# A change to a kernel

A Trainium2 kernel in raw Bass. Each change is traced through the code before it is run; then its result is given, and at the end why.

## The inputs

From the reference program:

~~~python
D_MODEL = 1024
BATCH = 1
SEQ = 256
DEPTH = 2
D_MIX = 2 * D_MODEL
SSD_WIDTH = D_MIX // 2
SSD_HEAD_DIM = 64
SSD_HEADS = SSD_WIDTH // SSD_HEAD_DIM
SSD_GROUPS = 2
SSD_STATE = 64
SSD_CONV = 4
SSD_CHUNK = 128
D_XBC = SSD_WIDTH + 2 * SSD_GROUPS * SSD_STATE
D_SSD_IN = SSD_WIDTH + D_XBC + SSD_HEADS
MLSTM_WIDTH = D_MIX // 4
MLSTM_HEAD_DIM = 128
MLSTM_HEADS = MLSTM_WIDTH // MLSTM_HEAD_DIM
MLSTM_CONV = 4
MLSTM_CHUNK = 128
D_MLSTM_IN = 2 * MLSTM_WIDTH + 2 * MLSTM_HEADS
RWKV_WIDTH = D_MIX // 4
RWKV_HEAD_DIM = 64
RWKV_HEADS = RWKV_WIDTH // RWKV_HEAD_DIM
RWKV_DECAY_RANK = 64
RWKV_AAA_RANK = 64
RWKV_GATE_RANK = 128
D_RWKV_IN = 3 * RWKV_WIDTH + RWKV_DECAY_RANK + RWKV_AAA_RANK + RWKV_GATE_RANK
D_IN = D_SSD_IN + D_MLSTM_IN + D_RWKV_IN
D_FF = 2816
FFN_HALF = 0.5
EPS = 1e-6
RWKV_GN_EPS = 64e-5
_first_inputs = first_inputs
_narrow_inputs = first_inputs
CTX_LEN = 256
GRID_W = 64
N_MIXERS = 2
FFN_DIM = 2816
N_FOURIER_GROUPS = 4
RET_HEADS = 4
N_MOD = 9
def setup_inputs(seed=0):
    out = dict(first_inputs(seed))
    for name, value in second_inputs(seed + 1).items():
        if name != "x":
            out[name + "_2"] = value
    return out
def setup_inputs(seed=0):
    import zlib
    import numpy as np
    out = dict(_drawn_inputs(seed))
    spreads = {}
    factors = {'ctx_2': 7.327,
     'c_ctx_2': 6.366,
     'ada_b_2': 8.0,
     'norm_g_2': 8.0,
     'final_g_2': 7.871,
     'four_b_2': 64.0,
     'ret_decay_2': 7.111}
    for name, (base, spread) in spreads.items():
        noise = np.random.default_rng([zlib.crc32(name.encode()), seed]).standard_normal(out[name].shape)
        drawn = base * np.exp(spread * noise) if base else spread * noise
        out[name] = jnp.asarray(drawn.astype(out[name].dtype))
    for name, factor in factors.items():
        out[name] = (out[name] * factor).astype(out[name].dtype)
    return out
~~~

## The kernel

This version passes the check below. Parts that the changes do not touch are left out, as marked.

~~~python
from contextlib import ExitStack
import numpy as np
import concourse.bass as bass
from concourse import mybir
F32 = mybir.dt.float32
F32R = mybir.dt.float32r
ALU = mybir.AluOpType
ACT = mybir.ActivationFunctionType
AX = mybir.AxisListType.X
P = 128
DECAY = float(np.exp(-0.5))
COLS1 = [("n1", 8), ("nm", 8), ("n2", 8), ("cw", 56), ("cb", 14), ("sn", 8), ("mn", 4), ("mu", 14),
# ... lines 13 to 26 left out
    def mark(self, *key):
        line = self.line
        line.n += 1
        if line.counting:
            line.at[(self.who, *key)] = line.at[(self.who, "end")] = line.n
        return line.sem, 1
# ... lines 33 to 40 left out
    def mark(self):
        return self.sem, 16
# ... lines 43 to 49 left out
        self.eng, self.chained, self.seen, self.before = eng or Counting(), chained, {}, None
        self.counting = eng is None
    def wait_ge(self, sem, n):
        if n > self.seen.get(sem.name, 0):
            self.seen[sem.name] = n
            if not self.counting:
                self.eng.wait_ge(sem, n)
# ... lines 57 to 60 left out
    def mark(self, part, *key):
        inc = part.mark(*key)
        self.before = part.line.sem, part.line.n
        return inc
# ... lines 65 to 70 left out
def bc(a, n):
    return a.unsqueeze(1).broadcast_to([a.shape[0], n, a.shape[1]])
# ... lines 73 to 80 left out
def half(c):
    return slice((c % 2) * 256, (c % 2) * 256 + 256)
# ... lines 83 to 94 left out
class Core:
    def __init__(self, nc, A, ctx):
        self.nc, self.A, self.ctx = nc, A, ctx
# ... lines 98 to 107 left out
        self.mask2 = m.take("mask2", 2, 128)
# ... lines 109 to 117 left out
        self.ps = [ctx.enter_context(nc.psum_tensor(f"ps{i}", [P, 512], F32)) for i in range(8)]
# ... lines 119 to 143 left out
    def area(self, his=2):
        return Map(self.nc, self.free + (8192 if his == 3 else 0))
    def col(self, l, name, i=0, n=1):
        at = l * NCOL1
        for nm, w in COLS1:
            if nm == name:
                break
            at += w
        return self.cols[:, at + i:at + i + n]
    def plan(self):
        phase, used, turn, count = {}, [], {}, [0] * RAW
        self.tiles, self.weights, self.phase = [], [], []
        places = 5
        for pos, name in enumerate(self.order):
# ... lines 158 to 161 left out
            places = s.places or places
# ... lines 163 to 180 left out
        for w, (s, n, r, width, pos) in enumerate(self.weights):
# ... lines 182 to 186 left out
            else:
                his = s.his_first if n == 0 and s.his_first else s.his
# ... lines 189 to 223 left out
        before = self.hislot[w][1]
# ... lines 225 to 234 left out
        for src, width, s, _, i, _, before in self.tiles:
# ... lines 236 to 247 left out
    def run(self, name, e, split=None):
        going = {}
        for pos, which in enumerate(self.order):
            s = self.stages[which]
            if which not in going:
                going[which] = {"pe": s.tensor, "ac": s.scalar, "dv": s.vector, "po": s.gpsimd}[name](e)
            for w in self.early[pos] if split else ():
                split(e, w)
            next(going[which], None)
            for w in self.late[pos] if split else ():
                split(e, w)
class Stage:
    phases, his, places, since, tail, spare, his_first, near, hold = 1, 0, 0, (), 1, None, 0, 5, {}
    def __init__(self, K, kind, who, after=()):
        self.K, self.after, self.tiles, self.mine, self.last_of = K, after, {}, [], {}
        self.pe, self.ac, self.dv, self.po = (Part(K.line(kind, e), who) for e in ("pe", "act", "dve", "pool"))
# ... lines 264 to 278 left out
class Setup(Stage):
    phases = 2
# ... lines 281 to 284 left out
        K, A = self.K, self.K.A
# ... lines 286 to 295 left out
        K, A = self.K, self.K.A
# ... lines 297 to 314 left out
class Ada(Stage):
    phases = 2 * 2 * 18 * 2 + 1
# ... lines 317 to 324 left out
        K, acc = self.K, self.K.acc
# ... lines 326 to 348 left out
        K, l, c = self.K, t // 18, 4 * (t % 18)
# ... lines 350 to 354 left out
        K = self.K
# ... lines 356 to 378 left out
class Norm(Stage):
    def __init__(self, K, who, before, rows, hs, xs, o, scale, bias=None, mod=None, turn=None):
        super().__init__(K, "norm", who)
        self.before, self.rows, self.hs, self.scale, self.bias, self.mod = before, rows, hs, scale, bias, mod
        self.xs, self.o = xs, o
        n = len(rows)
        self.turn, self.phases = turn or list(range(n)), n + 1
# ... lines 386 to 399 left out
        K = self.K
# ... lines 401 to 442 left out
    def scaled_act(self, a, t):
        a.wait_ge(*self.po["r", t])
        a().activation(self.xs[:, t, 512:1024], self.rows[t][:, 512:1024], ACT.Copy,
                       scale=self.r[:, t:t + 1]).then_inc(*a.mark(self.ac, "xs", t))
# ... lines 447 to 475 left out
        K, at = self.K, 8 * (3 * j + 1)
# ... lines 477 to 493 left out
        self.l, self.j, self.rows, self.phases, self.half = l, j, 2 * n, 2 * n + 1, half
        self.gb, self.dg, self.bank = gb, dg, bank
    def vector(self, v):
        K = self.K
# ... lines 498 to 557 left out
class Ffn(Stage):
# ... lines 559 to 561 left out
        self.his, self.places = (3, 8) if nt == 2 else (2, 7)
        self.rot, self.hf, self.tail, self.loads = rot, hf, nt, ()
        ph, j, n = 0, 0, 0
        self.groups, self.hold = [], {}
# ... lines 566 to 581 left out
        self.phases = ph + nt - 1
    def pair(self, k, j):
        ps = self.K.ps
# ... lines 585 to 595 left out
        K, nt, N, hs, hf = self.K, self.nt, 128 * self.nt, self.norm.hs, self.hf
# ... lines 597 to 652 left out
    def scalar(self, a):
# ... lines 654 to 658 left out
        for k, count in enumerate(self.parts):
            for j in range(count):
# ... lines 661 to 669 left out
                a().activation(self.hf[0][:, j, 0:N], s, ACT.Copy).then_inc(*a.mark(self.ac, "hi", J))
# ... lines 671 to 703 left out
class RowNorm(Stage):
    phases = 2
    def __init__(self, K, who, before, gain, junk, src, result=None, ctx=None):
        super().__init__(K, "rows", who)
        self.before, self.gain, self.junk, self.src, self.result, self.ctx = before, gain, junk, src, result, ctx
        self.loaded, self.stored = Loads(K.sem(who + "_gain"), 2 if ctx is not None else 1), Loads(K.sem(who + "_out"), 4)
        self.ms, self.r = K.st[:, 12:16].rearrange("p (t h) -> p t h", h=2), K.st[:, 48:50]
    def load(self, a):
        a().dma_start(self.gain, self.src.unsqueeze(0).broadcast_to([P, 1024])).then_inc(*self.loaded.mark())
        if self.ctx is not None:
            a().dma_start(self.ctx, self.K.A["ctx_2"].rearrange("o (t p) d -> p (o t) d",
                                                                p=P)).then_inc(*self.loaded.mark())
# ... lines 716 to 718 left out
        K = self.K
# ... lines 720 to 734 left out
        K = self.K
# ... lines 736 to 755 left out
class Mixer:
    def __init__(self, K, l):
# ... lines 758 to 760 left out
        self.small, self.xm = m.take(who + "small", 1024), m.take(who + "xm", 4, 256)
# ... lines 762 to 767 left out
        self.xc, self.dg = far.take(who + "xc", 14, 256), far.take(who + "dg", 2, 24)
# ... lines 769 to 779 left out
        prep = rwkv.over("prep")
        self.us = prep.take("us", 14, 256)
        self.sgw, self.ab, self.cwb, *self.t = (prep.take(n, 4, 256) for n in ("sgw", "ab", "cwb", "t0", "t1", "t2", "t3"))
        self.GH, self.nT = rwkv.take("GH", 16, 2, 128), rwkv.take("nT", 16, 128)
# ... lines 784 to 787 left out
        self.AB = yf[:, 0:2048].rearrange("p (u w n) -> p u w n", u=8, w=2)
        self.NN = yf[:, 2048:2816].rearrange("p (c h n) -> p c h n", c=3, h=4)
        self.S = scan.take("S", 4, 4, 64)
# ... lines 791 to 795 left out
        rest = Map(K.nc, first + 28672).over(who + "rest")
# ... lines 797 to 818 left out
class ProjRw(Stage):
    his, his_first, phases, places = 2, 3, 7, 5
    def __init__(self, K, l, M, norm):
        super().__init__(K, "prw", f"prw{l}")
        self.l, self.M, self.norm = l, M, norm
# ... lines 824 to 833 left out
        A, l, small = self.K.A, self.l, self.M.small
# ... lines 835 to 838 left out
    def scalar(self, a):
        K = self.K
        self.enter(a)
        a.wait_ge(*self.dv["nmu"])
        for q in range(7):
# ... lines 844 to 846 left out
            for m in range(2):
                i = 2 * q + m
                a().activation(self.M.us[:, i, :], K.ps[q % 4][:, m * 256:(m + 1) * 256], ACT.Copy,
                               scale=K.st[:, 300 + i:301 + i]).then_inc(*a.mark(self.ac, "us", i))
            yield
    def vector(self, v):
        K, us = self.K, self.M.us
# ... lines 854 to 864 left out
class Prep(Stage):
    phases = 8
    def __init__(self, K, l, M, proj):
        super().__init__(K, "prep", f"prep{l}", [proj])
        self.l, self.M = l, M
# ... lines 870 to 876 left out
        K, M, ps = self.K, self.M, self.K.ps
        t1, A, D = M.t[1], self.ac, self.dv
# ... lines 879 to 917 left out
        M, (q, T), b = self.M, divmod(n, 2), self.K.ps[n % 4]
        return (M.KBV[:, T * 8:T * 8 + 8, 0:64], v64(b)) if q == 1 else (self.turns[q][0][:, T, :], b[:, :])
    def turn_act(self, a, n):
        o, i = self.turned(n)
        a.wait_ge(*self.pe["turn", n])
        a().activation(o, i, ACT.Copy).then_inc(*a.mark(self.ac, "turn", n))
# ... lines 924 to 927 left out
    def scalar(self, a):
        K, M, l, ps = self.K, self.M, self.l, self.K.ps
# ... lines 930 to 936 left out
        for c in range(4):
            a.wait_ge(*self.pe["w", c | 1])
            a().activation(M.sgw[:, c, :], ps[c // 2][:, half(c)], ACT.Sigmoid,
                           bias=K.col(l, "w0", c)).then_inc(*a.mark(self.ac, "w", c))
        yield
        for c in range(4):
            a.wait_ge(*self.pe["a", c | 1])
            a().activation(M.ab[:, c, :], ps[2 + c // 2][:, half(c)], ACT.Sigmoid,
                           bias=K.col(l, "a0", c)).then_inc(*a.mark(self.ac, "a", c))
# ... lines 946 to 949 left out
        a().activation(M.sgw, M.sgw, ACT.Exp, scale=-DECAY).then_inc(*a.mark(self.ac, "before"))
# ... lines 951 to 953 left out
        a().activation(t2, M.cwb, ACT.Exp, scale=DECAY).then_inc(*a.mark(self.ac, "grow"))
        a.wait_ge(*self.pe["rk", 3])
        a.wait_ge(*self.dv["d4"])
        a().activation(t3, M.be, ACT.Exp, scale=DECAY).then_inc(*a.mark(self.ac, "rest"))
        a().activation(M.Wc.rearrange("p c a -> p (c a)").unsqueeze(2), cw4[:, :, 63:64], ACT.Exp,
                       scale=-DECAY).then_inc(*a.mark(self.ac, "Wc"))
        a().activation(M.cwb, M.cwb, ACT.Exp, scale=-DECAY).then_inc(*a.mark(self.ac, "fall"))
# ... lines 961 to 964 left out
    def vector(self, v):
        K, M, l, ps = self.K, self.M, self.l, self.K.ps
# ... lines 967 to 970 left out
        D = self.dv
        self.enter(v)
        for c in range(4):
            v().tensor_scalar(t0[:, c, :], k_[:, c, :], K.col(l, "kk", c), None, ALU.mult).then_inc(*v.mark(D, "kk", c))
# ... lines 975 to 1008 left out
        v.wait_ge(*self.ac["rest"])
# ... lines 1010 to 1020 left out
        self.turn_dve(v, 5)
        yield
# ... lines 1023 to 1029 stand in the diff
    def tensor(self, p):
        K, M, ps = self.K, self.M, self.K.ps
        E, D, A, G = self.pe, self.dv, self.ac, self.po
        self.enter(p)
        for T in range(2):
            tok = slice(T * 128, T * 128 + 128)
            for h in range(8):
                c, j = divmod(h, 2)
# ... lines 1038 to 1052 stand in the diff
            yield
            for L in range(5):
                for j in range(2):
# ... lines 1056 to 1058 left out
                        x = mm(p, ps[j][:, c * 128:(c + 1) * 128], M.CT[:, 4 * j + c, :], M.Tm[:, 4 * j + c, :])
                    x.then_inc(*p.mark(E, "x", T, L, j))
                yield
# ... lines 1062 to 1068 stand in the diff
                    if L < 4:
                        for c in range(4):
                            x = mm(p, ps[j][:, c * 128:(c + 1) * 128], M.TT[:, 4 * j + c, :], M.X[:, 4 * j + c, :])
                    x.then_inc(*p.mark(E, "u", T, L, j))
                yield
            for h in range(8):
                c, j = divmod(h, 2)
                x = mm(p, ps[0][:, h * 64:(h + 1) * 64], M.AB[:, 4 * j + c, 1, :], M.vt[:, T, h * 64:(h + 1) * 64])
# ... lines 1077 to 1092 left out
            for i in range(2):
                cc = 2 * T + i
                if cc == 3:
# ... lines 1096 to 1105 left out
                x.then_inc(*p.mark(E, "chunk", cc))
            yield
    def scalar(self, a):
# ... lines 1109 to 1115 stand in the diff
                    a().activation(M.X[:, 4 * j:4 * j + 4, :], v128(ps[j]), ACT.Copy).then_inc(*a.mark(self.ac, "X", T, L, j))
                yield
                yield
            for q in range(2):
                a.wait_ge(*self.pe["nT", T, q])
                a().activation(M.nT[:, T * 8 + 4 * q:T * 8 + 4 * q + 4, :], v128(ps[1 + q]), ACT.Copy,
                               scale=-1.0).then_inc(*a.mark(self.ac, "nT", T, q))
            a.wait_ge(*self.pe["nTT", T])
            a().activation(M.nTT[:, :, T * 128:T * 128 + 128], v128(ps[3]), ACT.Copy,
                           scale=-1.0).then_inc(*a.mark(self.ac, "nTT", T))
            yield
            yield
# ... lines 1128 to 1141 stand in the diff
                v().tensor_tensor(M.Tm[:, gs, :], v128(ps[j]), bc(K.l2, 4), ALU.mult).then_inc(*v.mark(D, "Tm0", T, j))
                v().tensor_tensor(M.Tm[:, gs, :], bc(K.ident, 4), M.Tm[:, gs, :],
                                  ALU.subtract).then_inc(*v.mark(D, "Tm", T, j))
            v().tensor_tensor(M.TT[:, 0:4, :], M.AB[:, 0:4, 0, :], bc(K.l2t, 4), ALU.mult).then_inc(*v.mark(D, "TTm", T))
            v().tensor_tensor(M.TT[:, 0:4, :], bc(K.ident, 4), M.TT[:, 0:4, :],
# ... lines 1147 to 1164 left out
            for i in range(2):
                cc = 2 * T + i
                if cc == 3:
                    continue
                v.wait_ge(*self.pe["chunk", cc])
                if cc:
                    for c in range(4):
                        v().scalar_tensor_tensor(out=M.MT[:, cc - 1, c, :], in0=K.i2, scalar=M.Wc[:, c, cc:cc + 1],
                                                 in1=ps[i][:, c * 128:c * 128 + 64], op0=ALU.mult,
                                                 op1=ALU.add).then_inc(*v.mark(D, "MT", cc, c))
                v().tensor_copy(M.NN[:, cc, :, :], v128(ps[i])[:, :, 64:128]).then_inc(*v.mark(D, "NN", cc))
            yield
    def gpsimd(self, g):
        K, M, G = self.K, self.M, self.po
        self.enter(g)
# ... lines 1180 to 1185 stand in the diff
            g().tensor_tensor(M.TT[:, 4:8, :], M.AB[:, 4:8, 0, :], bc(K.l2t, 4), ALU.mult).then_inc(*g.mark(G, "TTm", T))
            g().tensor_tensor(M.TT[:, 4:8, :], bc(K.ident, 4), M.TT[:, 4:8, :],
                              ALU.subtract).then_inc(*g.mark(G, "TT0", T, 1))
            yield
            for L in range(5):
                for j in range(2):
                    if L < 4:
                        gs = slice(4 * j, 4 * j + 4)
                        g.wait_ge(*self.pe["x", T, L, j])
                        g().tensor_tensor(M.CT[:, gs, :], M.AB[:, gs, 0, :], bc(K.lvl[L + 1], 4),
# ... lines 1196 to 1200 left out
class Scan(Stage):
    phases = 8
    def __init__(self, K, l, M, inv):
        super().__init__(K, "scan", f"scan{l}", [inv])
        self.l, self.M = l, M
        self.mu, self.va = (K.st[:, at:at + 16].rearrange("p (j a) -> p j a", j=2) for at in (16, 32))
    def tensor(self, p):
        K, M, ps, E, D = self.K, self.M, self.K.ps, self.pe, self.dv
        S = M.S
        self.enter(p)
        for cc in (1, 2):
            p.wait_ge(*(D["S1"] if cc == 1 else D["S", 2, 1]))
            for j in range(2):
                js = slice(64 * j, 64 * j + 64)
                for c in range(4):
                    x = mm(p, ps[2 * cc - 2 + j][js, c * 64:(c + 1) * 64], M.MT[js, cc - 1, c, :], S[js, cc, c, :])
                x.then_inc(*p.mark(E, "S", cc, j))
            yield
        p.wait_ge(*D["S", 3, 1])
        for j in range(2):
            js = slice(64 * j, 64 * j + 64)
            for cc in range(4):
                T, i = divmod(cc, 2)
                for c in range(4):
                    at = (T * 4 + c) * 64
                    x = mm(p, ps[j][64 * i:64 * i + 64, at:at + 64], M.nTT[js, c, cc * 64:cc * 64 + 64], S[js, cc, c, :])
            x.then_inc(*p.mark(E, "SA", j))
        yield
        p.wait_ge(*D["SA", 1])
        for j in range(2):
# ... lines 1231 to 1236 stand in the diff
                    mm(p, b[:, rg], M.GH[:, u, 0, :], M.SA[:, u, :], True, False)
                    mm(p, b[:, rg], M.GH[:, u, 1, :], M.vt[:, T, (2 * c + j) * 64:(2 * c + j + 1) * 64], False, False)
                    for i in range(2):
# ... lines 1240 to 1258 left out
        M, l = self.M, self.l
# ... lines 1260 to 1271 left out
    def gpsimd(self, g):
# ... lines 1273 to 1275 left out
        for j in range(2):
            va = self.va[:, j, :]
            g.wait_ge(*self.dv["va", j])
# ... lines 1279 to 1284 stand in the diff
        v().tensor_reduce(self.va[:, j, :], Ybj[:, :, j, :], AX, ALU.add).then_inc(*v.mark(self.dv, "va", j))
    def vector(self, v):
        K, M, l, ps, E, D = self.K, self.M, self.l, self.K.ps, self.pe, self.dv
        S = M.S
# ... lines 1289 to 1291 left out
        for cc in (1, 2):
            for j in range(2):
                js = slice(64 * j, 64 * j + 64)
# ... lines 1295 to 1305 stand in the diff
            if j:
                self.squares(v, 0)
            v.wait_ge(*E["Y", j])
# ... lines 1309 to 1318 left out
        for q in range(2):
            v.wait_ge(*E["out", q])
            for m in range(2):
                c = 2 * q + m
                v().tensor_scalar(tmp[:, m, :], ps[2 * q][:, m * 256:(m + 1) * 256], K.col(l, "lw", c), K.col(l, "lb", c),
                                  ALU.mult, ALU.add).then_inc(*v.mark(D, "ln", c))
            ys = M.yT[:, 12 + 2 * q:14 + 2 * q, :]
            v().tensor_tensor(ys, tmp, ys, ALU.add).then_inc(*v.mark(D, "skip", q))
# ... lines 1327 to 1333 stand in the diff
        for q in range(7):
            self.tiles[8 * q] = [(K.A["w_in_t"][l, 7 + q], 2048)]
# ... lines 1336 to 1338 left out
    def bank(self, q):
        return self.K.ps[4 + q % 4]
    def tensor(self, p):
        K, M, E, hx = self.K, self.M, self.pe, self.M.hx
        for q in range(7):
            wh, wl = (w.rearrange("p (k n) -> p k n", k=8) for w in self.ready(p, q))
            if q >= 4:
                p.wait_ge(*self.ev.dv["conv", 2 * q - 7])
            for m in range(2):
                c = slice(m * 128, (m + 1) * 128)
                for k in range(8):
                    self.norm.ready(p, k)
                    x = mm3(p, self.bank(q)[:, m * 256:(m + 1) * 256], wh[:, k, c], wl[:, k, c], hx[0][:, k, :],
# ... lines 1352 to 1357 left out
        p.wait_ge(*self.ev.dv["conv", 7])
        for T in range(2):
            c = slice(T * 128, (T + 1) * 128)
            for k in range(8):
                x = mm3(p, self.bank(7)[:, T * 32:T * 32 + 24], hx[0][:, k, c], hx[1][:, k, c], wh[:, k, :], wl[:, k, :],
                        k == 0, k == 7)
                if (T, k) == (1, 7):
                    x.then_inc(*p.mark(E, "tile", 7))
                if k % 2:
# ... lines 1367 to 1373 stand in the diff
                for T in range(2):
                    c = slice(T * 128, (T + 1) * 128)
                    for k in range(4):
                        kk = 4 * kh + k
                        x = mm3(p, self.bank(2 * q + T)[:, :], hx[0][:, kk, c], hx[1][:, kk, c], wh[:, k, :], wl[:, k, :],
# ... lines 1379 to 1382 left out
class RestOut(Stage):
    phases = 25
    def __init__(self, K, l, M, rest, inv):
        super().__init__(K, "rout", f"rout{l}")
        self.l, self.M, self.rest, self.inv = l, M, rest, inv
        rest.ev = self
    def scalar(self, a):
        K, M, E = self.K, self.M, self.rest.pe
        for c in range(14):
            if c in (10, 12):
# ... lines 1393 to 1398 stand in the diff
                       ACT.Copy).then_inc(*a.mark(self.ac, "dg"))
        yield
        for c in range(14):
            a.wait_ge(*self.dv["conv", c])
            a().activation(M.xc[:, c, :], M.xc[:, c, :], ACT.Silu, bias=K.col(self.l, "cb", c)).then_inc(*a.mark(self.ac, "xc", c))
            if c == 13:
# ... lines 1405 to 1408 left out
                a().activation(M.soft, M.soft, ACT.Exp, scale=-1.0).then_inc(*a.mark(self.ac, "exp"))
# ... lines 1410 to 1412 left out
        self.enter(a, [self.inv])
        for q in range(3):
            a.wait_ge(*E["tile", 9 + 2 * q])
            for T in range(2):
                o = M.zt[:, T, q * 512:(q + 1) * 512] if q < 2 else M.ot[:, T, :]
# ... lines 1418 to 1435 stand in the diff
                                         in1=M.xc[:, c, s:256], op0=ALU.mult, op1=ALU.add).then_inc(*v.mark(D, *key))
            yield
        yield
        R0, D = 56 * self.l, self.dv
        two = lambda a: a.rearrange("p (t h) -> p t h", t=2)
        v.wait_ge(*self.ac["dg"])
        v().tensor_tensor(two(M.raw[:, 0:32]), M.dg[:, :, 0:16], bc(K.rows[:, R0:R0 + 16], 2),
                          ALU.add).then_inc(*v.mark(D, "rate"))
        v().tensor_tensor(M.g8, M.dg[:, :, 16:24], bc(K.rows[:, R0 + 48:R0 + 56], 2), ALU.add).then_inc(*v.mark(D, "g8"))
# ... lines 1445 to 1451 left out
        v().tensor_scalar(M.nA, M.nA, -1.0, None, ALU.mult).then_inc(*v.mark(D, "A"))
        v().tensor_tensor(two(M.ad), two(M.dt), bc(M.nA, 2), ALU.mult).then_inc(*v.mark(D, "ad"))
# ... lines 1454 to 1456 left out
class Turned(Stage):
# ... lines 1458 to 1465 left out
    def turn_act(self, a, first, count, banks, name):
        for c in range(count):
            a.wait_ge(*self.pe["back", c // 2])
            a().activation(self.M.yc[first + c][0], self.K.ps[banks[c // 2]][:, half(c)], ACT.Copy,
                           scale=self.K.col(self.l, name, c)).then_inc(*a.mark(self.ac, "hi", c))
# ... lines 1471 to 1476 left out
class Ssd(Turned):
    phases = 16
    def __init__(self, K, l, M, scan, proj):
        super().__init__(K, "ssd", f"ssd{l}", [scan])
        self.l, self.M, self.proj = l, M, proj
# ... lines 1482 to 1486 left out
    def tensor(self, p):
        K, M, ps, E, D, A = self.K, self.M, self.K.ps, self.pe, self.dv, self.ac
        xc = M.xc
        self.enter(p)
        p.wait_ge(*self.proj.ac["xc", 9])
        p.wait_ge(*self.proj.dv["ad"])
        for T in range(2):
# ... lines 1494 to 1506 left out
        p().transpose(ps[1][:, 0:128], xc[:, 8, 0:128], K.ident).then_inc(*p.mark(E, "bt"))
# ... lines 1508 to 1538 left out
        T, g, q = n // 4, n // 2 % 2, n % 2
# ... lines 1540 to 1547 left out
        T, g, q, M = n // 4, n // 2 % 2, n % 2, self.M
# ... lines 1549 to 1557 left out
        M = self.M
# ... lines 1559 to 1562 left out
    def scalar(self, a):
        K, M, ps, E, D, A = self.K, self.M, self.K.ps, self.pe, self.dv, self.ac
        self.enter(a)
        for n in range(4):
            T, q = divmod(n, 2)
            a.wait_ge(*E["xt", n])
            a().activation(M.Xt[:, T, q * 512:(q + 1) * 512], ps[(n + 1) % 4][:, :], ACT.Copy).then_inc(*a.mark(A, "xt", n))
# ... lines 1570 to 1576 left out
        a().activation(M.Bt, ps[1][:, 0:128], ACT.Copy).then_inc(*a.mark(A, "bt"))
        for g in range(2):
            a.wait_ge(*E["cb", g])
            a().activation(M.cb[:, g, :, :], ps[2 + g][:, 0:256].rearrange("p (a b) -> p a b", b=128),
                           ACT.Copy).then_inc(*a.mark(A, "cb", g))
# ... lines 1582 to 1584 left out
        for n in range(11):
            if n < 7:
                self.decay(a, n + 1)
            if n == 2:
                a.wait_ge(*E["ss"])
                a().activation(M.Ss, ps[0][:, :], ACT.Copy).then_inc(*a.mark(A, "ss"))
# ... lines 1591 to 1602 left out
    def vector(self, v):
        K, M, ps, E, D, A = self.K, self.M, self.K.ps, self.pe, self.dv, self.ac
# ... lines 1605 to 1611 left out
        for T in range(2):
# ... lines 1613 to 1620 left out
        for n in range(10):
            if n < 7:
                self.segments(v, n + 1)
            if n < 8:
# ... lines 1625 to 1627 left out
                v().tensor_tensor(x, x, bc(M.cb[:, g, T, :], 4), ALU.mult).then_inc(*v.mark(D, "M", n))
# ... lines 1629 to 1652 left out
        K, M, T, g, q = self.K, self.M, n // 4, n // 2 % 2, n % 2
# ... lines 1654 to 1663 left out
        M = self.M
# ... lines 1665 to 1671 left out
    def gpsimd(self, g):
        K, M = self.K, self.M
# ... lines 1674 to 1678 left out
        for T in range(2):
# ... lines 1680 to 1682 left out
        for n in range(11):
            yield
            if n in (6, 9):
# ... lines 1686 to 1689 left out
                g().tensor_tensor(m, m, K.st[:, 500:501].broadcast_to([P, 2]), ALU.pow).then_inc(*g.mark(self.po, "r", T))
class Mlstm(Turned):
    phases = 20
    def __init__(self, K, l, M, scan, proj, ssd):
        super().__init__(K, "ml", f"ml{l}", [scan, proj])
        self.l, self.M, self.proj, self.ssd = l, M, proj, ssd
# ... lines 1696 to 1706 left out
    def tensor(self, p):
        K, M, ps, E, D, A = self.K, self.M, self.K.ps, self.pe, self.dv, self.ac
        xcc, xm, qT, kT, vt, Dm = M.xc[:, 10:14, :], M.xm, self.qT, self.kT, self.vt, self.Dm
# ... lines 1710 to 1712 left out
        for T in range(2):
# ... lines 1714 to 1716 left out
        for T in range(2):
# ... lines 1718 to 1737 left out
        for T in range(2):
# ... lines 1739 to 1759 left out
        for T in range(2):
# ... lines 1761 to 1793 left out
    def scalar(self, a):
        K, M, ps, E, D, A = self.K, self.M, self.K.ps, self.pe, self.dv, self.ac
# ... lines 1796 to 1801 left out
        for n in range(4):
# ... lines 1803 to 1808 left out
            a().activation((self.qT, self.kT)[i][:, 2 * q:2 * q + 2, :], v256(ps[(6, 7, 4, 5)[n]]), ACT.Copy,
                           scale=(1.0, sc)[i]).then_inc(*a.mark(A, "qk", n))
# ... lines 1811 to 1815 left out
        a().activation(M.kt, v128(ps[6]), ACT.Copy, scale=sc).then_inc(*a.mark(A, "kt"))
        self.weights(a, 1)
        yield
        for T in range(2):
            a.wait_ge(*E["v", T])
            a().activation(self.vt[:, T, :, :], v128(ps[4 if T else 7]), ACT.Copy).then_inc(*a.mark(A, "v", T))
# ... lines 1822 to 1829 left out
        for T in range(2):
# ... lines 1831 to 1859 left out
        K, M, ps, E, D, A = self.K, self.M, self.K.ps, self.pe, self.dv, self.ac
# ... lines 1861 to 1868 left out
        for T in range(2):
# ... lines 1870 to 1895 left out
        for T in range(2):
# ... lines 1897 to 1920 left out
        for T in range(2):
# ... lines 1922 to 1935 left out
        for T in range(2):
# ... lines 1937 to 1941 left out
class MixOut(Stage):
    his, phases, places, near, tail = 2, 9, 5, 3, 2
    def __init__(self, K, who, M, rest, scan, ssd, ml, src, finish):
        super().__init__(K, "out", who, [scan, rest])
        self.M, self.ssd, self.ml, self.finish = M, ssd, ml, finish
# ... lines 1947 to 1959 left out
        K = self.K
# ... lines 1961 to 2004 left out
class Out(Stage):
    his, phases, tail = 2, 9, 2
    def __init__(self, K, who, after, src, yT, ys, finish, places):
        super().__init__(K, "out", who, after)
        self.places = places
# ... lines 2010 to 2015 left out
        K, ys = self.K, self.ys
# ... lines 2017 to 2067 left out
class Fourier(Stage):
    his, phases, places, tail = 2, 15, 7, 4
    def __init__(self, K, who, before, l, rows, finish):
        super().__init__(K, "four", who)
        self.before, self.l, self.rows, self.finish = before, l, rows, finish
# ... lines 2073 to 2082 left out
    def bank(self, n):
        return self.K.ps[n % 7]
# ... lines 2085 to 2092 left out
        K, E = self.K, self.pe
# ... lines 2094 to 2148 left out
    def scalar(self, a):
        K, E, A, l = self.K, self.pe, self.ac, self.l
# ... lines 2151 to 2154 left out
        for s in range(2):
            for i in range(21):
# ... lines 2157 to 2169 left out
                elif i >= 16:
# ... lines 2171 to 2181 left out
                    if g == 4:
# ... lines 2183 to 2186 left out
                        a().activation(self.fx[0][0:5, half(s)], self.mid[0:5, :], ACT.Copy).then_inc(*a.mark(A, "hi", s, 4))
# ... lines 2188 to 2203 left out
    def norm_act(self, a, s):
        for t in range(2):
            a.wait_ge(*self.po["r", s, t])
            a().activation(self.xs[s][:, t, 512:1024], self.rows[2 * s + t][:, 512:1024], ACT.Copy,
                           scale=self.r[:, t:t + 1]).then_inc(*a.mark(self.ac, "xs", s, t))
    def vector(self, v):
        K, E, D, l = self.K, self.pe, self.dv, self.l
# ... lines 2211 to 2215 left out
        for s in range(2):
            for i in range(21):
                n = 21 * s + i
                if self.mine_dve(n):
# ... lines 2220 to 2223 left out
                    elif i < 16:
                        t, g = divmod(i - 8, 4)
                        v().tensor_copy(self.Z[:, t, g, :], self.bank(n)[:, 0:257]).then_inc(*v.mark(D, "e", n))
# ... lines 2227 to 2234 left out
                    else:
                        if s == 0:
                            v().memset(self.mid[0:5, :], 1.0).then_inc(*v.mark(D, "ones"))
                        v().tensor_copy(self.mid[0:4, :], self.bank(n)[0:4, 0:256]).then_inc(*v.mark(D, "e", n))
# ... lines 2239 to 2287 left out
class Ret(Stage):
    his, phases, places = 2, 26, 6
# ... lines 2290 to 2296 left out
        self.M, self.Mb, self.w = m.take("rM", 4, 256), m.take("rMb", 4, 256), m.take("rw", 4, 256)
# ... lines 2298 to 2307 left out
        K, hs = self.K, self.norm.hs
# ... lines 2309 to 2325 left out
        K, hs, D, A, n = self.K, self.norm.hs, self.dv, self.ac, 6 * h + first + kh
# ... lines 2327 to 2340 left out
        K, ps, E, D, A = self.K, self.K.ps, self.pe, self.dv, self.ac
# ... lines 2342 to 2381 left out
    def scalar(self, a):
        K, ps, E, D, A, C = self.K, self.K.ps, self.pe, self.dv, self.ac, self.K.A
# ... lines 2384 to 2393 left out
        for h in range(4):
            a.wait_ge(*E["tile", 6 * h + 1])
            a().activation(self.qk[:, 0], v256(ps[0]), ACT.Copy).then_inc(*a.mark(A, "qk", h, 0))
            for m in range(2):
                a().activation(self.qk[:, 1:3, m, :], v256(ps[1 + m]), ACT.Copy,
                               scale=0.0625).then_inc(*a.mark(A, "qk", h, 1 + m))
            if h:
                a.wait_ge(*D["w", h - 1, 1])
            a().activation(self.M, self.far[:, 0], ACT.Exp, scale=self.lg[:, h:h + 1]).then_inc(*a.mark(A, "M", h))
            a().activation(self.Mb, self.far[:, 1], ACT.Exp, scale=self.lg[:, 4 + h:5 + h]).then_inc(*a.mark(A, "Mb", h))
            yield
            a.wait_ge(*E["tile", 6 * h + 3])
            for t in range(4):
                a().activation(self.v[:, t, :], ps[3 + t][:, :], ACT.Copy).then_inc(*a.mark(A, "v", h, t))
# ... lines 2408 to 2418 left out
            for q in range(2):
                a.wait_ge(*E["turn", h, q])
                a().activation(self.yT[:, 4 * h + 2 * q:4 * h + 2 * q + 2, :], v256(ps[4 + q]),
                               ACT.Copy).then_inc(*a.mark(A, "yT", h, q))
            yield
    def vector(self, v):
        K, ps, E, D, A = self.K, self.K.ps, self.pe, self.dv, self.ac
# ... lines 2426 to 2444 left out
            v().tensor_tensor(self.M, self.M, self.Mb, ALU.add).then_inc(*v.mark(D, "M", h))
# ... lines 2446 to 2468 left out
    def gpsimd(self, g):
# ... lines 2470 to 2473 left out
        for h in range(4):
# ... lines 2475 to 2478 left out
            g().tensor_tensor(va, va, self.K.st[:, 500:501].broadcast_to([P, 2]), ALU.pow).then_inc(*g.mark(self.po, "r", h))
            yield
            yield
def network(K):
    A, order, stages = K.A, K.order, K.stages
# ... lines 2484 to 2487 left out
    def run(s):
        order.append(s.key)
# ... lines 2490 to 2532 left out
    def first(l, which, before, since=()):
# ... lines 2534 to 2549 left out
    def mixers(l, before):
        M = Mixer(K, l)
        norm = put(f"mn{l}", Norm(K, f"mn{l}", [before], K.xa, M.hx, K.at(ROWS, f"mn{l}xs", 2, 1024),
                                  K.at(ROWS + 8192, f"mn{l}no", 3, 512), lambda c, s: K.col(l, "nm", c)))
        prw = put(f"prw{l}", ProjRw(K, l, M, norm))
        prep = put(f"prep{l}", Prep(K, l, M, prw))
        inv = put(f"inv{l}", Inv(K, l, M, prep))
        scan = put(f"scan{l}", Scan(K, l, M, inv))
        rest = put(f"rest{l}", Rest(K, l, M, norm, prep))
        ev = put(f"rout{l}", RestOut(K, l, M, rest, inv))
        ssd = put(f"ssd{l}", Ssd(K, l, M, scan, ev))
        ml = put(f"ml{l}", Mlstm(K, l, M, scan, ev, ssd))
        out = put(f"out{l}", MixOut(K, f"out{l}", M, rest, scan, ssd, ml, A["w_out"][l], Whole(K.xa)))
        def beside(s, *counts):
            for n in counts:
                run(s)
                for i in range(n):
                    run(rest)
        def conv(n=1):
            for _ in range(n):
                run(ev)
# ... lines 2571 to 2593 stand in the diff
            run(rest)
        beside(scan, 10)
        conv(2)
        for s in "osmsmsmsmsmsmsmsmsmsmsmsmsmsmsmsmomomomomoo":
            run({"s": ssd, "m": ml, "o": out}[s])
        return out, [ssd, ml]
    def half_ffn(l, j, nt, parts, rows, before, xs, o, hs, gb, rot, fin, hf, spare, turn=None):
        name, N = f"half{l}{j}", 128 * nt
        gb, dg = K.at(gb, name + "gb", nt // 2, 1024), K.at(gb + 2048 * nt, name + "dg", 4, 128)
# ... lines 2603 to 2607 left out
        gates = put(name + "g", Gates(K, name + "g", [norm], l, j, nt // 2, 0.5, gb, dg, 6 if nt == 4 else 3))
# ... lines 2609 to 2614 left out
    K.setup, K.ada = setup, put("ada", Ada(K, setup))
    run(setup)
    K.opening = {0: 3, 1: 4}
    ct = Map(K.nc, K.end - 8192).take("ct", 2, 1024)
    both = K.xa + [ct[:, t, :] for t in range(2)]
# ... lines 2620 to 2626 left out
    norm, gates, half = half_ffn(0, 0, 4, [11, 11], both, rows1, ROWS, ROWS + 16384, (0, 72704), 16384, 93184, 89088,
                                 (ROWS, 50176), 16384, [2, 3, 0, 1])
# ... lines 2629 to 2632 left out
    gb, dg, rot = K.at(49152, "four_gb", 2, 1024), K.at(57344, "four_dg", 4, 128), K.at(59392, "four_fin", 2, 512)
# ... lines 2634 to 2657 left out
    gb, dg, rot = K.at(57344, "retgb", 1, 1024), K.at(61440, "retdg", 4, 128), K.at(63488, "retfin", 2, 512)
# ... lines 2659 to 2709 left out
def constants():
# ... lines 2711 to 2721 left out
    strict, incl = (ch & (a < b)).astype(f), (ch & (a <= b)).astype(f)
# ... lines 2723 to 2731 left out
    inv = (f(10000.0) ** (-np.arange(64, dtype=f) / f(64))).astype(f)
# ... lines 2733 to 2741 left out
def layout(x):
    col = lambda a: np.ascontiguousarray(a).reshape(-1, 128).T
# ... lines 2744 to 2780 left out
    cc = []
    for l in range(2):
        cw = np.concatenate([x["ssd_conv_w"][l], x["mlstm_conv_w"][l]], 1)
        cw = cw.reshape(4, 14, 128).transpose(2, 1, 0).reshape(128, 56)
# ... lines 2785 to 2813 left out
~~~

## The check

Each version is built for the chip and then run in the instruction-level simulator with its race detector on. The run must end, and the outputs must be finite and agree with the reference within bounds. A version can fail by a data race, a semaphore race, a deadlock, NaN or inf, wrong values, a read of memory that it has not written, or a refusal by the build. The simulator fills memory that was never written with NaN and refuses most reads of bytes that still belong to an earlier tile. The race detector takes semaphore waits and drains, with what follows from them, as order. Queue order serves between TensorE's matmuls and transposes, except in the row-tile case below; on another engine it does not order a compute instruction's write after an earlier compute instruction's read, whatever the distance. It also counts as data races, when nothing orders them, two engines on one PSUM bank and 32-partition quadrant, reads included; two matmuls from different row tiles of one tiling mode into one bank and quadrant; and two Pool instructions in which different Q7 cores both read or both write the same 16 partitions, the cores being counted from each operand's start partition. A wait on an engine's compute instruction covers its earlier compute instructions. Most reads of SBUF or PSUM bytes last written under another tensor's name are refused, padding included.

## Change 1, to the kernel above

~~~diff
--- before.py
+++ after.py
@@ -1023,7 +1023,7 @@
         self.turn_dve(v, 7)
         yield
 class Inv(Stage):
-    phases = 26
+    phases = 28
     def __init__(self, K, l, M, prep):
         super().__init__(K, "inv", f"inv{l}", [prep])
         self.M = M
@@ -1038,15 +1038,17 @@
                 js = slice(64 * j, 64 * j + 64)
                 b = ps[h % 4]
                 kr = M.KR[js, 2 * c + T, :, :].rearrange("p a b -> p (a b)")
+                if h == 4:
+                    yield
                 if h >= 4:
-                    p.wait_ge(*D["GH", T, h - 4])
+                    p.wait_ge(*D["AB", T, h - 4])
                 elif T:
                     p.wait_ge(*(D["NN", 1] if h < 2 else A["nT", 0, 1] if h == 2 else A["nTT", 0]))
                 mm(p, b[:, 0:256], M.be[js, c, tok], kr)
                 mm(p, b[:, 256:512], M.ch[js, c, tok], kr).then_inc(*p.mark(E, "g", T, h))
             for j in range(2):
                 js = slice(64 * j, 64 * j + 64)
-                p.wait_ge(*D["GH", T, 4 + j])
+                p.wait_ge(*D["AB", T, 4 + j])
                 for c in range(4):
                     x = mm(p, ps[j][:, c * 128:(c + 1) * 128], M.KR[js, 2 * c + T, 0, :], M.be[js, c, tok])
                 x.then_inc(*p.mark(E, "tm", T, j))
@@ -1062,7 +1064,7 @@
                 for j in range(2):
                     if L == 0:
                         p.wait_ge(*(G if j else D)["TT0", T, j])
-                        p.wait_ge(*D["GH", T, 6 + j])
+                        p.wait_ge(*D["AB", T, 6 + j])
                     p.wait_ge(*A["X", T, L, j])
                     for c in range(4):
                         x = mm(p, ps[2 + j][:, c * 128:(c + 1) * 128], M.X[:, 4 * j + c, :], M.TT[:, 4 * j + c, :])
@@ -1109,7 +1111,12 @@
         K, M, ps = self.K, self.M, self.K.ps
         self.enter(a)
         for T in range(2):
-            yield
+            for h in range(8):
+                a.wait_ge(*self.pe["g", T, h])
+                a().activation(M.GH[:, T * 8 + h, :, :], ps[h % 4][:, :].rearrange("p (a b n) -> p a b n", a=2, b=2)[:, :, 1, :],
+                               ACT.Copy).then_inc(*a.mark(self.ac, "GH", T, h))
+                if h % 4 == 3:
+                    yield
             for L in range(5):
                 for j in range(2):
                     a.wait_ge(*self.pe["x", T, L, j])
@@ -1128,14 +1135,15 @@
     def vector(self, v):
         K, M, ps, D = self.K, self.M, self.K.ps, self.dv
         self.enter(v)
-        strict, incl = (bc(K.mask2[:, i, :], 2) for i in range(2))
+        strict = bc(K.mask2[:, 0, :], 2)
         for T in range(2):
             for h in range(8):
                 c, j = divmod(h, 2)
                 g4 = ps[h % 4][:, :].rearrange("p (a b n) -> p a b n", a=2, b=2)
-                v.wait_ge(*self.pe["g", T, h])
+                v.wait_ge(*self.ac["GH", T, h])
                 v().tensor_tensor(M.AB[:, 4 * j + c, :, :], g4[:, :, 0, :], strict, ALU.mult).then_inc(*v.mark(D, "AB", T, h))
-                v().tensor_tensor(M.GH[:, T * 8 + h, :, :], g4[:, :, 1, :], incl, ALU.mult).then_inc(*v.mark(D, "GH", T, h))
+                if h == 3:
+                    yield
             for j in range(2):
                 gs = slice(4 * j, 4 * j + 4)
                 v.wait_ge(*self.pe["tm", T, j])
@@ -1180,6 +1188,8 @@
         for T in range(2):
             for j in range(2):
                 gs = slice(4 * j, 4 * j + 4)
+                if j == 0:
+                    yield
                 g.wait_ge(*self.dv["AB", T, 7])
                 g().tensor_tensor(M.CT[:, gs, :], M.AB[:, gs, 0, :], bc(K.lvl[0], 4),
                                   ALU.mult).then_inc(*g.mark(G, "CT", T, 0, j))
@@ -1231,6 +1241,7 @@
             js = slice(64 * j, 64 * j + 64)
             b = ps[2 + j]
             for T in range(2):
+                p.wait_ge(*D["GH", j, T])
                 for c in range(4):
                     u = T * 8 + 2 * c + j
                     rg = slice((T * 4 + c) * 64, (T * 4 + c + 1) * 64)
@@ -1279,6 +1290,10 @@
             g().tensor_scalar(va, va, 1.0 / 64, 64e-5, ALU.mult, ALU.add).then_inc(*g.mark(self.po, "ms", j))
             g().tensor_tensor(va, va, self.K.st[:, 500:501].broadcast_to([P, 8]), ALU.pow).then_inc(*g.mark(self.po, "r", j))
             yield
+    def causal(self, v, j, T):
+        x = self.M.GH.rearrange("p (a j) k n -> p a j k n", j=2)[:, 4 * T:4 * T + 4, j, :, :]
+        m = self.K.mask2[:, 1, :].unsqueeze(1).unsqueeze(1).broadcast_to([P, 4, 2, 128])
+        v().tensor_tensor(x, x, m, ALU.mult).then_inc(*v.mark(self.dv, "GH", j, T))
     def squares(self, v, j):
         Ybj = self.M.Yb.rearrange("p (a j) n -> p a j n", j=2)
         v.wait_ge(*self.ac["sq", j])
@@ -1295,11 +1310,14 @@
                 v.wait_ge(*E["S", cc, j])
                 v().tensor_tensor(S[js, cc + 1, :, :], v64(ps[2 * cc - 2 + j])[js, 0:4, :], M.NN[js, cc, :, :],
                                   ALU.add).then_inc(*v.mark(D, "S", cc + 1, j))
+            self.causal(v, 0, cc - 1)
             yield
         SAj, nTj, Ybj, Ycj = (a.rearrange("p (a j) n -> p a j n", j=2) for a in (M.SA, M.nT, M.Yb, M.Yc))
         for j in range(2):
             v.wait_ge(*E["SA", j])
             v().tensor_tensor(SAj[:, :, j, :], v64(ps[j]), nTj[:, :, j, 64:128], ALU.add).then_inc(*v.mark(D, "SA", j))
+        for T in range(2):
+            self.causal(v, 1, T)
         yield
         for j in range(2):
             yield
@@ -1327,7 +1345,7 @@
             v().tensor_tensor(ys, ys, v256(ps[2 * q + 1]), ALU.mult).then_inc(*v.mark(D, "ys", q))
         yield
 class Rest(Stage):
-    his, phases, places = 2, 112, 3
+    his, phases, places, hold = 2, 112, 3, {1: 4}
     def __init__(self, K, l, M, norm, prep):
         super().__init__(K, "rest", f"rest{l}")
         self.M, self.norm, self.prep = M, norm, prep
@@ -1367,7 +1385,8 @@
                     yield
         for q in range(3):
             p.wait_ge(*(self.ev.ac["n", 0, 1] if q == 2 else self.ev.dv["conv", 13 if q else 11]))
-            p.wait_ge(*self.ev.ac["dg"])
+            if q == 1:
+                p.wait_ge(*self.ev.ac["dg"])
             for kh in range(2):
                 n = 8 + 2 * q + kh
                 wh, wl = (w.rearrange("p (k n) -> p k n", k=4) for w in self.ready(p, n))
@@ -1393,6 +1412,11 @@
                 a.wait_ge(*E["tile", c // 2])
                 a().activation(M.xm[:, c - 10:c - 8, :], v256(self.rest.bank(c // 2)),
                                ACT.Copy).then_inc(*a.mark(self.ac, "xm", c))
+            if c % 2 == 0:
+                a.wait_ge(*E["tile", c // 2])
+                for i in (c, c + 1):
+                    a().activation(M.xc[:, i, :], self.columns(i), ACT.Copy,
+                                   scale=K.col(self.l, "cw", 4 * i + 3)).then_inc(*a.mark(self.ac, "tap", i))
             yield
         a.wait_ge(*E["tile", 7])
         a().activation(M.dg, self.rest.bank(7)[:, 0:64].rearrange("p (t n) -> p t n", t=2)[:, :, 0:24],
@@ -1418,18 +1442,13 @@
                 a().activation(o, self.rest.bank(2 * q + T)[:, :],
                                ACT.Silu if q < 2 else ACT.Sigmoid).then_inc(*a.mark(self.ac, "n", q, T))
             yield
+    def columns(self, c):
+        return self.rest.bank(c // 2)[:, half(c)] if c < 10 else self.M.xm[:, c - 10, :]
     def vector(self, v):
         K, M, D = self.K, self.M, self.dv
         for c in range(14):
-            q = c // 2
-            if c < 10:
-                v.wait_ge(*self.rest.pe["tile", q])
-                u = self.rest.bank(q)[:, half(c)]
-            else:
-                v.wait_ge(*self.ac["xm", c - c % 2])
-                u = M.xm[:, c - 10, :]
-            v().tensor_scalar(M.xc[:, c, :], u, K.col(self.l, "cw", 4 * c + 3), None,
-                              ALU.mult).then_inc(*v.mark(D, "tap", c, 0))
+            u = self.columns(c)
+            v.wait_ge(*self.ac["tap", c | 1])
             for s in range(1, 4):
                 key = ("conv", c) if s == 3 else ("tap", c, s)
                 v().scalar_tensor_tensor(out=M.xc[:, c, s:256], in0=u[:, 0:256 - s], scalar=K.col(self.l, "cw", 4 * c + 3 - s),
@@ -2571,23 +2590,41 @@
         join(before, norm)
         for _ in range(prw.phases):
             run(prw)
-        beside(prep, 0, 6, 6, 8, 2, 4, 4, 2)
-        conv(2)
-        for T in range(2):
-            beside(inv, 2)
-            for i in range(5):
-                beside(inv, 1)
-                conv()
-                beside(inv, 1 if T or i > 2 else 2)
+        for i in range(4):
+            run(rest)
+        beside(prep, 0, 4, 6, 6, 2, 4, 2, 0)
+        beside(inv, 1, 1)
+        conv()
+        beside(inv, 1, 1)
+        conv()
+        beside(inv, 1, 2)
+        conv()
+        beside(inv, 1, 2)
+        conv()
+        beside(inv, 1, 1)
+        conv()
+        beside(inv, 1, 1)
+        conv()
+        beside(inv, 1, 2)
+        conv()
+        beside(inv, 2, 1)
+        conv()
+        beside(inv, 1, 1)
+        for i in range(2):
+            beside(inv, 1)
             conv()
-            beside(inv, 1, 1 + T)
+            beside(inv, 1)
+        beside(inv, 1, 1, 1)
         conv()
+        beside(inv, 2, 2)
+        conv()
+        beside(inv, 3)
         beside(scan, 4)
         conv()
         beside(scan, 4)
-        conv()
+        conv(2)
         beside(scan, 6)
-        conv(5)
+        conv(7)
         beside(scan, 3, 3, 4, 4)
         conv()
         for i in range(10):
~~~

### Trace

1. Hunks in order.
- `Inv.phases` 26 to 28.
- `Inv.tensor`: extra `yield` at h == 4. Waits on `D["GH", T, ..]` become `D["AB", T, ..]` for banks ps[0..3].
- `Inv.scalar`: eight ACT copies per T from ps[h % 4] into GH, two yields where one stood.
- `Inv.vector`: waits on ACT's GH, writes AB only, extra yield at h == 3.
- `Inv.gpsimd`: extra yield at j == 0.
- `Scan.tensor`: waits on `D["GH", j, T]`.
- `Scan`: new `causal` masks GH in place on DVE, four calls.
- `Rest`: `hold` {1: 4}; the `dg` wait now stands only at q == 1.
- `RestOut.scalar`: ACT writes tap 0 into xc, pairwise. `RestOut.vector`: DVE starts from that tap.
- `mixers`: a new interleaving of rest, prep, inv, scan and conv.

2. Banks in `Inv`. PE h=0 writes bank 0 and marks g. ACT waits g and copies the b=1 half. DVE waits `self.ac["GH", T, 0]` and reads the b=0 half of the same bank. Can ACT and DVE meet there? No, because DVE begins after ACT's completion increment. PE h=4 waits `D["AB", T, 0]`, which follows both reads. Middle trip h=5: bank 1 waits AB 1. Last trip h=7: bank 3 waits AB 3. `tm` into ps[j] waits AB 4+j, and `u` into ps[2+j] waits AB 6+j. All four banks are covered. For T=1, h<4 keeps its old waits on NN, nT and nTT, the later readers of those banks.

3. DVE lost its direct wait on PE's g. AB at T=1 overwrites what PE and Pool read at T=0. ACT's GH(1,h) waited g(1,h), which PE issues and finishes after its T=0 matmuls, so the order follows through ACT.

4. GH as a buffer. It shares the rwkv map with prep's `us`, and ACT is its new writer. `self.enter(a)` precedes the copies, and the stage is built with `[prep]`. The body of `enter` is left out. The printed ACT writes of X and nT in this stage rest on the same entry.

5. Is the mask applied to exactly the same elements? u = T*8 + 2c + j. The view `(a j) k n` sliced `4*T:4*T+4, j` gives a = 4T+c, so index 2a+j = 8T+2c+j. For j=1, T=1 these are 9, 11, 13, 15, which are the u of `Scan.tensor`. Four calls cover all 16 entries once each. The broadcast is [P,4,2,128] against x [P,4,2,128], all in SBUF and starting at partition 0. It has three free dims, and the Trainium skill's page on DVE scalar operands names three 3-D patterns for this form, so it fits. The product is the same as before, only formed from SBUF.

6. Order around `causal`. DVE waited on every GH(T,h) during Inv, so ACT's writes are seen. PE's Y matmuls wait `D["GH", j, T]` before reading GH. Calls (0,0) and (0,1) stand in the cc loop, and (1,0) and (1,1) after the SA adds. None of them waits on Y, so there is no cycle. Does anything read GH unmasked in Inv? The printed matmuls there use KR, be, ch, AB, vt, X, TT, CT and Tm; lines 1077 to 1092 and 1096 to 1105 are left out.

7. Yields per T in Inv. ACT: 2 + 10 + 2 = 14. PE gains one on the old 13, as do DVE and Pool. Twice 14 is 28, matching `phases`. PE's phase 0 holds g0..3, and phase 1 holds g4..7 and tm. ACT and DVE split at the same place. Pool's CT lands in phase 1 behind AB 7, before PE's x in phase 2. The stages stay aligned.

8. Conv taps. For even c, ACT waits `E["tile", c // 2]` and writes xc[c] and xc[c+1]. DVE waits `self.ac["tap", c | 1]`, so both ACT reads of the bank are done before DVE reads it. Pair 0,1 is bank 4 and pair 2,3 is bank 5, so ACT running ahead touches another bank. PE q=4 rewrites bank 4 behind conv 1, q=5 bank 5 behind conv 3, and q=7 bank 7 behind conv 7. For c=10, ACT copies bank 5 to xm, then reads xm in the next activation on its own engine. Is that read after write ordered? The queue object keeps `self.before` and a `chained` flag and each instruction is issued through `a()`; its body is left out. DVE's in-place tap chain is written in the same style, though that alone proves nothing for ACT. This remains a small doubt. DVE's own read of xm is covered by tap 11, later in ACT's queue than xm.

9. Operands: Copy with a [P,1] scale stands already in `ProjRw.scalar`, and PSUM is readable by ACT. The column `4 * i + 3` is the same weight. DVE's xc[s:256] updates follow the full-width tap, so no column is left unwritten.

10. The reduced `dg` wait. ACT reads bank 7 for dg. q=0 writes banks 4 and 5, whose last readers are conv 9 and xm 10; `conv 11` covers both. q=1 writes banks 6 and 7 behind conv 13 and dg. q=2 returns to banks 4 and 5 behind `n, 0, 1`. Dropping it elsewhere is sound.

11. Schedule totals. Prep has 8 counts. Inv: 16 + 2 + 4 + 3 + 2 + 1 = 28. Rest: 4 + 24 + 36 = 64 before scan, plus 28 + 10 + 10 = 112. Conv: 8 + 2 + 1 + 1 + 1 + 2 + 7 + 1 + 2 = 25. Scan: 8. Every total matches its `phases`.

12. Could ACT's new tile waits deadlock? Tile q ends at rest run 8(q+1).
- conv 1 comes at 30 runs, needing 8.
- conv 7 (tile 3) comes at 45, needing 32.
- conv 9 (tile 4) comes at 51, needing 40.
- conv 11 (tile 5) comes at 57, needing 48.
- conv 13 (tile 6) comes at 68, needing 56.
- conv 15 (dg, tile 7) comes at 72, needing 64.
- conv 23 comes at 92, needing 80.

In the other direction, run 33 needs conv 2, issued at 32. Run 41 needs conv 4, issued at 38. Run 49 needs conv 6, issued at 42. Run 57 needs conv 8, issued at 48. Run 65 needs conv 12, issued at 61. Run 81 needs convs 14 and 15, issued at 72. Run 97 needs conv 23, issued at 92. Run 65 would have hung under the old dg wait, since conv 15 comes at 72; the moved wait closes that.

13. Four rest runs now precede prep. They write bank 4, while ProjRw and the printed Prep lines use banks 0 to 3, and they need hx, already awaited by ProjRw. Weight slots come from `plan`, whose use of `hold` is left out. Nothing printed shows a conflict.

14. Weighing: no printed line yields a fault. The riskiest new access is DVE's read of the PSUM bank that ACT also reads, closed by `v.wait_ge(*self.ac["GH", T, h])`. Next is PE's read of GH, closed by `p.wait_ge(*D["GH", j, T])`. Residual risk lies in the unseen slot plan and the chaining on ACT. The forecast is a pass.

Verdict before the run: it passes the check (chance of passing: 84 in 100).

### Result

The version passed the check. It also gave the right result on a Trainium2 chip.

## Why change 1 passed

A near version failed with a data race:

~~~text
PsumBankConflict: PSUM bank conflict (core 0): Activation READ(ps0) and the earlier DVE READ(ps0) both use PSUM bank 0, partitions 0-31, and nothing orders them: the earlier instruction is DVE instruction #246 and engine Activation is only synchronized with DVE instructions through #245.
Prior Instruction I-24612 : DVE TensorTensor wait:S[s_inv_pe]>=1 out=[dt.float32@m0yT_94_set:[[4096, 128], [1, 256]]] in=[dt.float32@ps0_set:[[512, 128], [256, 2], [1, 128]], dt.float32@mask2_69_set:[[256, 128], [0, 2], [1, 128]]] op=AluOpType.mult  update:S[s_inv_dve]++1
[cut]
~~~

From that version to this one:

~~~diff
--- before.py
+++ after.py
@@ -1043,5 +1043,4 @@
                 if h >= 4:
                     p.wait_ge(*D["AB", T, h - 4])
-                    p.wait_ge(*A["GH", T, h - 4])
                 elif T:
                     p.wait_ge(*(D["NN", 1] if h < 2 else A["nT", 0, 1] if h == 2 else A["nTT", 0]))
@@ -1051,5 +1050,4 @@
                 js = slice(64 * j, 64 * j + 64)
                 p.wait_ge(*D["AB", T, 4 + j])
-                p.wait_ge(*A["GH", T, 4 + j])
                 for c in range(4):
                     x = mm(p, ps[j][:, c * 128:(c + 1) * 128], M.KR[js, 2 * c + T, 0, :], M.be[js, c, tok])
@@ -1068,5 +1066,4 @@
                         p.wait_ge(*(G if j else D)["TT0", T, j])
                         p.wait_ge(*D["AB", T, 6 + j])
-                        p.wait_ge(*A["GH", T, 6 + j])
                     p.wait_ge(*A["X", T, L, j])
                     for c in range(4):
@@ -1144,5 +1141,5 @@
                 c, j = divmod(h, 2)
                 g4 = ps[h % 4][:, :].rearrange("p (a b n) -> p a b n", a=2, b=2)
-                v.wait_ge(*self.pe["g", T, h])
+                v.wait_ge(*self.ac["GH", T, h])
                 v().tensor_tensor(M.AB[:, 4 * j + c, :, :], g4[:, :, 0, :], strict, ALU.mult).then_inc(*v.mark(D, "AB", T, h))
                 if h == 3:
@@ -1416,7 +1413,9 @@
                 a().activation(M.xm[:, c - 10:c - 8, :], v256(self.rest.bank(c // 2)),
                                ACT.Copy).then_inc(*a.mark(self.ac, "xm", c))
-            a.wait_ge(*E["tile", c // 2])
-            a().activation(M.xc[:, c, :], self.columns(c), ACT.Copy,
-                           scale=K.col(self.l, "cw", 4 * c + 3)).then_inc(*a.mark(self.ac, "tap", c))
+            if c % 2 == 0:
+                a.wait_ge(*E["tile", c // 2])
+                for i in (c, c + 1):
+                    a().activation(M.xc[:, i, :], self.columns(i), ACT.Copy,
+                                   scale=K.col(self.l, "cw", 4 * i + 3)).then_inc(*a.mark(self.ac, "tap", i))
             yield
         a.wait_ge(*E["tile", 7])
@@ -1450,5 +1449,5 @@
         for c in range(14):
             u = self.columns(c)
-            v.wait_ge(*self.ac["tap", c])
+            v.wait_ge(*self.ac["tap", c | 1])
             for s in range(1, 4):
                 key = ("conv", c) if s == 3 else ("tap", c, s)
~~~

The easiest place to break is the PSUM bank that two engines now read. ACT copies one half of `ps[h % 4]` into GH and DVE reads the other half for AB. `v.wait_ge(*self.ac["GH", T, h])` puts DVE's read after ACT's. PE's waits on `D["AB", ..]` then cover both readers.

The near version had DVE wait on `self.pe["g", T, h]`, the same event ACT waits on, so the two reads could overlap. Its message names a DVE TensorTensor with `wait:S[s_inv_pe]>=1` against an Activation read of ps0, partitions 0-31. The Activation instruction is not named; it is likely the GH copy for T=0, h=0. The rule comes from the check's text and the Trainium skill's page on PSUM: two engines on one bank and quadrant collide, reads included, even at disjoint columns.

The conv taps had the same fault in waiting. With `self.ac["tap", c]`, DVE could read a bank for even c while ACT read it for c+1. The pairwise taps and `self.ac["tap", c | 1]` close this; no run shows that part alone (not run).

The moved mask is sound: four `causal` calls cover all 16 GH entries, and PE waits for `D["GH", j, T]` before Y.

The trace in hindsight. The forecast was right. Steps 2 and 8 decided it: each names the ACT wait that orders DVE's read of the shared bank. One remark in step 12 is not established: that run 65 would have hung under the old `dg` wait. ACT's `dg` copy itself waits only for tile 7, which ends at rest run 64, and a later call in the order is a hang only if ACT must first wait for PE work behind run 65, which no printed line shows (not run). Recounted: 28 inv phases, 25 conv, 8 scan and 112 rest; conv 1 at rest run 30, conv 15 at 72, conv 23 at 92. Step 4 rested on the body of `enter`, step 6 partly on unprinted matmuls, step 8 on the left-out chaining for xm, step 13 on `plan`; the content of conv 23 in step 12 also sits behind left-out yields. The pass settles these doubts for the simulator, and the separate chip run gave the right result.

To carry over. When one engine's two reads of a PSUM bank are split between ACT and DVE, check that one reader waits on the other and not merely on the matmul, even for disjoint columns, and that a neighbouring tile in the same bank is covered too.
